# A change to a kernel

A Trainium2 kernel in raw Bass. Each change is traced through the code before it is run; then its result is given, and at the end why.

## The inputs

From the reference program:

~~~python
D_MODEL = 1024
BATCH = 1
SEQ = 1024
DEPTH = 1
GRID_W = 64
CTX_LEN = 256
RET_HEADS = 4
RET_DV = D_MODEL // (2 * RET_HEADS)
RET_DK = RET_DV // 2
HG_HEADS = 4
HG_DV = D_MODEL // (2 * HG_HEADS)
HG_DK = HG_DV
RET_QK_W = RET_HEADS * RET_DK
RET_V_W = RET_HEADS * RET_DV
HG_K_W = HG_HEADS * HG_DK
HG_V_W = HG_HEADS * HG_DV
PROJ_WIDTHS = (RET_QK_W, RET_QK_W, RET_V_W, RET_V_W, HG_K_W, HG_K_W, HG_K_W, HG_V_W, HG_V_W)
PROJ_W = sum(PROJ_WIDTHS)
CHUNK = 64
ROPE_BASE = 10000.0
EPS = 1e-6
N_EXPERTS = 32
TOP_K = 4
D_FF = D_MODEL
SWIGLU_LIMIT = 7.0
SWIGLU_ALPHA = 1.702
MOE_BLOCK = 128
kernel_name = "hybrid_retention_hgrn2_moe_dit"
_drawn_inputs = setup_inputs
def setup_inputs(seed: int = 0) -> dict:
    key = jax.random.key(seed)
    ks = jax.random.split(key, 20)
    f32 = jnp.float32
    sd = D_MODEL ** -0.5
    nrm = lambda k, s: jax.random.normal(k, s, f32)
    return {
        "x": nrm(ks[0], (BATCH, SEQ, D_MODEL)),
        "c": nrm(ks[1], (BATCH, D_MODEL)),
        "ctx": nrm(ks[2], (BATCH, CTX_LEN, D_MODEL)),
        "c_ctx": nrm(ks[3], (D_MODEL,)),
        "w_ada": nrm(ks[4], (DEPTH, D_MODEL, 6 * D_MODEL)) * sd,
        "b_ada": nrm(ks[5], (DEPTH, 6 * D_MODEL)) * 0.02,
        "norm_mix_w": 1.0 + 0.02 * nrm(ks[6], (DEPTH, D_MODEL)),
        "norm_ffn_w": 1.0 + 0.02 * nrm(ks[7], (DEPTH, D_MODEL)),
        "w_in": nrm(ks[8], (DEPTH, D_MODEL, PROJ_W)) * sd,
        "w_out": nrm(ks[9], (DEPTH, D_MODEL, D_MODEL)) * sd,
        "hg_lb": nrm(ks[10], (DEPTH + 1, 2, HG_K_W)) * 0.5,
        "hg_norm_w": 1.0 + 0.02 * nrm(ks[11], (DEPTH, HG_DV)),
        "router_w": nrm(ks[12], (DEPTH, D_MODEL, N_EXPERTS)) * sd,
        "router_b": nrm(ks[13], (DEPTH, N_EXPERTS)) * 0.01,
        "w1": nrm(ks[14], (DEPTH, N_EXPERTS, D_MODEL, 2 * D_FF)) * sd,
        "b1": nrm(ks[15], (DEPTH, N_EXPERTS, 2 * D_FF)) * 0.02,
        "w2": nrm(ks[16], (DEPTH, N_EXPERTS, D_FF, D_MODEL)) * (D_FF ** -0.5),
        "b2": nrm(ks[17], (DEPTH, N_EXPERTS, D_MODEL)) * 0.02,
        "norm_final_w": 1.0 + 0.02 * nrm(ks[18], (D_MODEL,)),
    }
def setup_inputs(seed=0):
    import zlib
    import numpy as np
    out = dict(_drawn_inputs(seed))
    spreads = {}
    factors = {'hg_lb': 2.714,
     'hg_norm_w': 2.982,
     'router_b': 2.855,
     'b1': 6.587,
     'b2': 8.0,
     'norm_final_w': 2.874}
    for name, (base, spread) in spreads.items():
        noise = np.random.default_rng([zlib.crc32(name.encode()), seed]).standard_normal(out[name].shape)
        drawn = base * np.exp(spread * noise) if base else spread * noise
        out[name] = jnp.asarray(drawn.astype(out[name].dtype))
    for name, factor in factors.items():
        out[name] = (out[name] * factor).astype(out[name].dtype)
    return out
~~~

## The kernel

This version passes the check below. Parts that the changes do not touch are left out, as marked.

~~~python
from contextlib import ExitStack
from itertools import accumulate
import numpy as np
import concourse.bass as bass
from concourse import mybir
F32 = mybir.dt.float32
F32R = mybir.dt.float32r
U32 = mybir.dt.uint32
I32 = mybir.dt.int32
ALU = mybir.AluOpType
ACT = mybir.ActivationFunctionType
AX = mybir.AxisListType
P = 128
D = 1024
KT = D // P
CTX, SEQ = 256, 1024
CT, LT = CTX // P, SEQ // P
NT = CT + LT
N = CTX + SEQ
HEADS = 4
# ... lines 21 to 23 left out
NE = 32
TOPK = 4
# ... lines 26 to 28 left out
PARTS = SEQ // CAP
UNITS = NE + TOPK * SEQ // CAP
SLOTS = 4
WSLOT = 2048
PIECES, RING = 12, 4
SBUF_TOP = 229344
LEVELS = [64, 32, 16, 8, 4, 2, 1]
FINE = LEVELS[2:]
# ... lines 37 to 71 left out
class Steps:
    def __init__(self, engine, sem, base=0):
        self.engine, self.sem, self.base, self.n = engine, sem, base, 0
# ... lines 75 to 78 left out
    def wait(self, n=None):
        self.engine.wait_ge(self.sem, self.base + (self.n if n is None else n))
# ... lines 81 to 83 left out
class Machine:
    def __init__(self, nc, ctx):
        self.nc, self.ctx, self.sem_ctx, self.sems = nc, ctx, ctx, []
    def sb(self, name, shape, dt=F32):
        return self.ctx.enter_context(self.nc.sbuf_tensor(name, shape, dt))
    def sb_twice(self, name, shape):
        at = -(-self.nc.sbuf_base // 32) * 32
        x = self.sb(name, shape)
        return x, self.nc.alloc_sbuf_tensor_at(name + "_r", shape, F32R, offset=at)
    def ps(self, name, shape=(P, 512), dt=F32):
        return self.ctx.enter_context(self.nc.psum_tensor(name, list(shape), dt))
    def sem(self, name):
        self.sems.append(self.sem_ctx.enter_context(self.nc.semaphore(name)))
# ... lines 97 to 106 left out
def modulate(nc, m, dram, keep):
    with ExitStack() as ctx:
# ... lines 109 to 176 left out
        def _(act):
# ... lines 178 to 187 left out
            for i in range(NT):
# ... lines 189 to 193 left out
                act.activation(rstd[:, i:i + 1], ms[:, i:i + 1], ACT.Sqrt, scale=1.0 / D, bias=eps[:]).then_inc(root_ready, 1)
# ... lines 195 to 202 left out
        def _(v):
# ... lines 204 to 242 left out
            bias = cols[:, 0:16]
# ... lines 244 to 287 left out
    at = h * P + (O_ZF, O_ZB, O_HQ)[i]
# ... lines 289 to 292 left out
def hgrn2(nc, m, dram, keep):
    with ExitStack() as ctx:
        t = Machine(nc, ctx).stage(keep)
        HT = LT // 2
# ... lines 297 to 303 stand in the diff
        EARLY_FIRST = 2
        row_of = lambda x: NT - EARLY + (x + EARLY - 4) % EARLY
        slots, slots_r, uT, ulo, uhi, ident = keep["slots"], keep["slots_r"], keep["uT"], keep["uT_r"], keep["uhi"], keep["ident"]
        AN = CTX + HN
# ... lines 308 to 318 stand in the diff
        last_sig = at("h_last_sig", SEQ, B_at, F32)
        early_at = -(-nc.sbuf_base // 32) * 32
        kdec = [t.sb(f"h_kdec{d}", [P, N]) for d in range(2)]
        ktok0 = t.sb("h_ktok", [P, NT, P])
        ktok = [ktok0[:], kdec[0][:].rearrange("p (i n) -> p i n", n=P)]
        scan = t.sb("h_scan", [P, HN])
# ... lines 325 to 336 stand in the diff
        first_end = nc.sbuf_base
        st = [t.sb(f"h_st{i}", [P, P]) for i in range(2)]
        picked = t.sb("h_picked", [P, NF, FB])
        middle = t.sb("h_middle", [P, 2, 2, LT])
# ... lines 341 to 371 left out
        cumulated ahead_set middles keys_ready exped totals dec_ready turned ktok_ready u_done states lev_sum lev_sub lev_exp lev_mul lev_ready s_done
        picked st_ready o_done squared mean_ready root_ready o_ready early_high early_low rows_done rows_taken""".split()
        S = {x: t.sem("h_" + x) for x in names}
# ... lines 375 to 380 stand in the diff
        def chunk_used(e, n):
            h, i = divmod(n, 3)
# ... lines 383 to 401 left out
        def key_pieces(h, d):
            return (keyA[d][:], slice(0, AN)), (keyB[h % 2][d][:], slice(AN, N))
        def cum_pieces(h):
            return (cumA[:], slice(0, AN)), (cumB[h % 2][:], slice(AN, N))
        def ahead_pieces(h):
            return tuple((x[:].rearrange("p (i n) -> p i n", n=STEP), part) for x, part in ((aheadA, slice(0, AN)), (aheadB[h % 2], slice(AN, N))))
        def latent_key(h, d, half):
            return keyB[h % 2][d][:] if half else keyA[d][:, CTX:]
        def latent_cum(h, half):
            return cumB[h % 2][:] if half else cumA[:, CTX:]
# ... lines 412 to 417 stand in the diff
            return last_sig[:] if h == HEADS - 1 else kdec[1][:, 0:SEQ]
        def gate_bank(x):
            return ps[x % 4] if x < LT else pj[x % 2]
        def view(x, hl):
            return x.rearrange("p (b f n) -> p b f n", f=2, n=hl)
        @block.sync
        def _(sp):
# ... lines 425 to 461 left out
            sp.dma_start(nw[:], dram["hg_norm_w"].to_broadcast((P, P))).then_inc(S["const_in"], 16)
# ... lines 463 to 491 left out
        def _(pe):
# ... lines 493 to 509 left out
            def turned_products(h, i, chunk, a, z):
# ... lines 511 to 515 left out
                hi, lo = Whi[c % 2], Wlo[c % 2]
# ... lines 517 to 525 left out
            def queries(h, j):
                turned_products(h, 6 + j, 2, CTX + j * 512, CTX + (j + 1) * 512).then_inc(S["q_done"], 1)
# ... lines 528 to 545 left out
            def early_rows(x):
                if x < 2:
                    pe.wait_ge(S["q_ready"], 2 * HEADS - 1 + x)
                else:
                    pe.wait_ge(S["rows_taken"], x - 1)
                tok = slice(row_of(x) * P, (row_of(x) + 1) * P)
                out = pj[x % 2]
                for k in range(KT):
                    half, c = k // KH, slice(k % KH * 512, (k % KH + 1) * 512)
                    if x == 0 and k % KH == 0:
                        pe.wait_ge(S["early_low"], half + 1)
                    pe.matmul(out[:], uhi[:, k, tok], early_hi[half][:, c], start=(k == 0), stop=False)
                    pe.matmul(out[:], uhi[:, k, tok], slots_r[half][:, c], start=False, stop=False)
                    mm = pe.matmul(out[:], ulo[:, k, tok], early_hi[half][:, c], start=False, stop=(k == KT - 1))
                mm.then_inc(S["rows_done"], 1)
            def turn_keys(h, n):
                d, g = divmod(n, 3)
                pe.wait_ge(S["dec_ready"], 6 * h + 2 * d + 2)
                if n == 0:
                    pe.wait_ge(S["states"], 2 * (LT + 1) * h)
# ... lines 566 to 584 left out
            def scores(h, j):
                half, i = divmod(j, HT)
                out = ps[j % 4]
                if j >= 4:
                    pe.wait_ge(S["picked"], 2 * (LT * h + j - 3))
                elif j == 0:
# ... lines 591 to 598 stand in the diff
                        for key_at, query_at in ((a, a + hl), (a + hl, a)):
                            pe.matmul(out[key_at:key_at + hl, query_at:query_at + hl], wk[:, l, i * P + key_at:i * P + key_at + hl],
                                      wq[:, l, i * P + query_at:i * P + query_at + hl], start=True, stop=True)
                for r in range(NF):
                    for a in range(0, P, FB):
                        c = slice(i * P + a, i * P + a + FB)
                        mm = pe.matmul(out[a:a + FB, P + r * FB:P + (r + 1) * FB], wk[:, r + 2, c], wq[:, r + 2, c], start=True, stop=True)
                mm.then_inc(S["s_done"], 1)
            def output(h, j):
                n = LT * h + j
                if j == 0:
                    pe.wait_ge(S["dec_ready"], 6 * h + 6)
                    pe.wait_ge(S["states"], 2 * (LT + 1) * (h + 1))
                pe.wait_ge(S["picked"], 2 * n + 1)
                pe.wait_ge(S["st_ready"], n + 1)
                if j == HT:
                    pe.wait_ge(S["o_ready"], LT * h + HT)
# ... lines 616 to 648 left out
            for h in range(HEADS):
                more = h + 1 < HEADS
# ... lines 651 to 691 left out
        def _(act):
# ... lines 693 to 700 left out
            def high_chunk(n):
                act.wait_ge(w_in[n % 2], 16 * (n // 2 + 1))
                act.activation(Whi[n % 2], W[n % 2], ACT.Copy).then_inc(S["cw_high"], 1)
# ... lines 704 to 720 left out
            def copy_z(h, i):
                d, j = divmod(i, 3)
# ... lines 723 to 731 stand in the diff
                for d in range(2):
                    act.wait_ge(S["z_copied"], 6 * h + 3 * d + 3)
# ... lines 734 to 740 stand in the diff
                    act.wait_ge(S["z_sig"], 4 * h + 2 * d + 2)
                    for (x, _), (to, _), (ahead, _) in zip(key_pieces(h, d), cum_pieces(h), ahead_pieces(h)):
                        act.activation(ahead[:, :, 1:STEP] if d else to, tiles(x) if d else x, ACT.Ln, scale=bound[:, h, d, 1:2], bias=bound[:, h, d, 0:1]).then_inc(S["logf"], 1)
            def key_decays(h):
                act.wait_ge(S["cumulated"], 6 * h + 3)
                act.wait_ge(S["u_done"], 6 * h)
                for x, part in cum_pieces(h):
                    for i, to in enumerate(range(part.start, part.stop, P)):
                        k = act.activation(kdec[0][:, to:to + P], tiles(x)[:, i], ACT.Exp, scale=-1.0, bias=tiles(x)[:, i, P - 1:P])
# ... lines 750 to 752 left out
                for x, part in ahead_pieces(h):
                    act.activation(tiles(kdec[1][:, part]), x[:, :, 0:P], ACT.Exp).then_inc(S["exped"], 1)
            def query_decays(h):
                act.wait_ge(S["o_done"], LT * h)
                for half in range(2):
                    act.activation(qdec[0][:, half * HN:(half + 1) * HN], latent_cum(h, half), ACT.Exp).then_inc(S["exped"], 1)
# ... lines 759 to 763 left out
            def totals(h):
                for x, part in cum_pieces(h):
                    act.activation(total[:, 0, part.start // P:part.stop // P], tiles(x)[:, :, P - 1], ACT.Exp).then_inc(S["totals"], 1)
                for x, part in ahead_pieces(h):
                    act.activation(total[:, 1, part.start // P:part.stop // P], x[:, :, P], ACT.Exp).then_inc(S["totals"], 1)
            def query_sig(h, j):
                act.wait_ge(S["q_done"], 2 * h + j + 1)
                act.wait_ge(S["s_done"], LT * h)
# ... lines 772 to 777 left out
                act.activation(ktok[d][:, 4 * g:4 * g + m_, :], tb[n % 2][:, 0:m_ * P].rearrange("p (i n) -> p i n", i=m_), ACT.Copy).then_inc(S["ktok_ready"], 1)
            def gate_sig(h):
# ... lines 780 to 826 stand in the diff
                for j in range(half * HT, half * HT + HT):
                    if h or j:
                        act.wait_ge(S["squared"], LT * h + j)
                    act.activation(sq[:], po[:, (j % HT) * P:(j % HT + 1) * P], ACT.Square, accum_out=ms[:, j:j + 1]).then_inc(S["squared"], 1)
# ... lines 831 to 864 left out
            for n in range(2, 6):
                output_gate(4 + n)
                turned_keys(0, n)
# ... lines 868 to 896 stand in the diff
                    query_sig(h + 1, 0)
                elif EARLY > EARLY_FIRST + 3:
                    early_rows(EARLY - 1)
                roots(h, 1)
                if more:
                    query_sig(h + 1, 1)
                    if h + 2 < HEADS:
                        high_chunk(3 * h + 6)
                    query_decays(h + 1)
                    totals(h + 1)
                    for n in range(6):
                        turned_keys(h + 1, n)
                        levels(h + 1, 0, ((), (0,), (), (1,), (), (2,))[n])
                    if h + 2 == HEADS:
# ... lines 911 to 932 stand in the diff
            def gates(h):
                g.wait_ge(S["g_sig"], h + 1)
                g.tensor_tensor(gate_row, gate_tanh(h), gate_row, ALU.mult).then_inc(S["gate_part"], 1)
                g.wait_ge(S["gate_part"], h + 1)
                g.tensor_tensor(gate, gate, nw[:].unsqueeze(1).to_broadcast((P, LT, P)), ALU.mult).then_inc(S["gate_ready"], 1)
            def roots(h, half):
                x = ms[:, half * HT:(half + 1) * HT]
                g.wait_ge(S["squared"], LT * h + (half + 1) * HT)
# ... lines 941 to 943 left out
            t.clear_stale(g)
            g.wait_ge(S["const_in"], 64)
# ... lines 946 to 959 stand in the diff
        @block.vector
        def _(v):
# ... lines 962 to 974 left out
            def low_chunk(n):
                v.wait_ge(S["cw_high"], n + 1)
                v.tensor_tensor(Wlo[n % 2], W[n % 2], Whi[n % 2].bitcast(F32), ALU.subtract).then_inc(S["cw_low"], 1)
# ... lines 978 to 1006 left out
            def middles(h, d):
                v.wait_ge(S["cumulated"], 6 * h + 3 * d + 3)
                for half in range(2):
                    c = (latent_ahead(h, half) if d else tiles(latent_cum(h, half)))[:, :, HALF_TILE - 1 + d]
                    v.tensor_scalar(middle[:, h % 2, d, half * HT:(half + 1) * HT], c, -1.0, None, ALU.mult).then_inc(S["middles"], 1)
# ... lines 1012 to 1016 left out
                    v.tensor_tensor(kdec[d][:, part], kdec[d][:, part], x, ALU.mult).then_inc(S["dec_ready"], 1)
            def decayed_queries(h, d):
# ... lines 1019 to 1039 stand in the diff
                v.wait_ge(S["o_done"], LT * h)
                if h == 0:
                    v.wait_ge(S["g_done"], LT)
                v.wait_ge(S["u_done"], 6 * h + 3 * d + 3)
                U = lambda i: ups[3 * d + i // 4][:, (i % 4) * P:(i % 4 + 1) * P]
                x, a = state[d], total[:, d, :]
                s.link(v.tensor_copy(x[:, LT, :], U(d)))
                first, order = (0, range(LT - 1)) if d == 0 else (LT - 1, range(LT - 1, 0, -1))
                s.link(v.scalar_tensor_tensor(x[:, first, :], x[:, LT, :], a[:, 1 - d:2 - d], U(1 - d), ALU.mult, ALU.add))
                for j in order:
                    to = j + 1 if d == 0 else j - 1
                    s.link(v.scalar_tensor_tensor(x[:, to, :], x[:, j, :], a[:, CT + j:CT + j + 1], U(CT + j), ALU.mult, ALU.add))
                assert s.n == LT + 1
            def pick(h, j):
                n = LT * h + j
                v.wait_ge(S["s_done"], n + 1)
                if n:
                    v.wait_ge(S["st_ready"], n)
                if n >= 2:
                    v.wait_ge(S["o_done"], n - 1)
                v.tensor_tensor(st[j % 2][:], ps[j % 4][:, 0:P], far[:], ALU.mult).then_inc(S["picked"], 1)
                v.tensor_tensor(picked[:], ps[j % 4][:, P:P + NF * FB].rearrange("p (r n) -> p r n", r=NF), masks[:], ALU.mult).then_inc(S["picked"], 1)
                v.wait_ge(S["picked"], 2 * n + 2)
                v.tensor_reduce(near[j % 2][:], picked[:].rearrange("p r n -> p n r"), AX.X, ALU.add).then_inc(S["st_ready"], 1)
            def finish(h, half):
                v.wait_ge(S["root_ready"], 2 * h + half + 1)
                v.wait_ge(S["gate_ready"], h + 1)
                for j in range(half * HT, half * HT + HT):
                    v.scalar_tensor_tensor(gate[:, j, :], po[:, (j % HT) * P:(j % HT + 1) * P], ms[:, j:j + 1], gate[:, j, :], ALU.mult, ALU.mult).then_inc(S["o_ready"], 1)
# ... lines 1069 to 1091 left out
            for h in range(-1, HEADS):
                now, more = h >= 0, h + 1 < HEADS
                if now:
                    if h == 0:
                        low_chunk(3)
                    pick(h, 0)
# ... lines 1098 to 1111 stand in the diff
                if h == 0:
                    v.wait_ge(S["g_done"], 2 * LT)
                    set_ahead(aheadB[1])
                if now:
                    pick(h, HT + 1)
                    pick(h, HT + 2)
                if more:
# ... lines 1119 to 1121 left out
                if more:
# ... lines 1123 to 1129 left out
                    if now:
# ... lines 1131 to 1133 left out
                        if h + 2 < HEADS:
                            low_chunk(3 * h + 6)
# ... lines 1136 to 1139 left out
                    for l in range(NL):
                        level(h + 1, 0, l)
# ... lines 1142 to 1150 stand in the diff
def load_row_weights(sp, dram, keep, n, half):
    i = (2 * n + half) % SLOTS
    w = dram["w_in"][0].rearrange("(k p) n -> p k n", p=P)[:, half * (KT // 2):(half + 1) * (KT // 2), ROW_JOBS[n]:ROW_JOBS[n] + 512]
    sp.dma_start(keep["slots"][i][:].rearrange("p (k n) -> p k n", k=KT // 2), w).then_inc(keep["p_w_in"][i], 16)
def project_retention(nc, m, dram, keep):
    with ExitStack() as ctx:
# ... lines 1157 to 1171 left out
        S = {x: t.sem("p_" + x) for x in names}
# ... lines 1173 to 1243 left out
        def _(act):
# ... lines 1245 to 1248 left out
            for n, (to, first, end) in enumerate(JOBS):
                if n == 2:
                    act.wait_ge(S["row_summed"], 1)
                for i in range(first, end):
# ... lines 1253 to 1258 left out
                    if n < 2:
                        act.activation(to[:, i - first, :], pb[x % 4][:], ACT.Copy).then_inc(S["taken"], 1)
                    else:
                        act.activation(to[:, i - first, :], pb[x % 4][:], ACT.Sigmoid).then_inc(S["g_sig"], 1)
# ... lines 1263 to 1318 left out
def retention(nc, m, dram, keep):
    with ExitStack() as ctx:
# ... lines 1321 to 1339 left out
        S = {x: t.sem("r_" + x) for x in names}
# ... lines 1341 to 1351 left out
        def _(pe):
# ... lines 1353 to 1374 left out
            def scores(h, g):
# ... lines 1376 to 1381 left out
                mm.then_inc(S["s_done"], 1)
# ... lines 1383 to 1402 left out
            for h in range(HEADS):
                more = h + 1 < HEADS
# ... lines 1405 to 1419 left out
        def _(act):
# ... lines 1421 to 1434 left out
            def turned_qk(h):
                for g in range(2):
                    act.wait_ge(S["qk_turned"], 2 * h + g + 1)
                    if h >= 2:
                        act.wait_ge(S["s_done"], 2 * (h - 1))
# ... lines 1440 to 1447 left out
            def roots(h, g):
# ... lines 1449 to 1458 left out
                act.activation(x, x, ACT.Sqrt, scale=1.0 / P, bias=eps[:]).then_inc(S["root_ready"], 1)
# ... lines 1460 to 1480 left out
        def _(v):
            c = Steps(v, S["dve"])
            def states(h):
                s_ = state[h % 2]
                v.wait_ge(S["u_done"], h * 3 + 3)
                if h >= 2:
                    v.wait_ge(S["o_done"], 2 * (h - 1))
                U = lambda b, i: pu[i // 4][b * RDK:(b + 1) * RDK, (i % 4) * P:(i % 4 + 1) * P]
                X = lambda b, j: s_[b * RDK:(b + 1) * RDK, j, :]
                g0, g1 = dcol[0:RDK, h, 4:5], dcol[RDK:, h, 4:5]
                c.did(v.tensor_copy(X(0, LT), U(0, 0)))
                c.link(v.tensor_copy(X(1, LT), U(1, 1)))
                c.did(v.scalar_tensor_tensor(X(0, 0), X(0, LT), g0, U(0, 1), ALU.mult, ALU.add))
                c.link(v.scalar_tensor_tensor(X(1, LT - 1), X(1, LT), g1, U(1, 0), ALU.mult, ALU.add))
                for j in range(LT - 1):
                    n = LT - 1 - j
                    c.did(v.scalar_tensor_tensor(X(0, j + 1), X(0, j), g0, U(0, CT + j), ALU.mult, ALU.add))
                    x = v.scalar_tensor_tensor(X(1, n - 1), X(1, n), g1, U(1, CT + n), ALU.mult, ALU.add)
                    c.link(x)
                v.sem_inc(S["states_ready"], 1)
            def masked(h, g):
                v.wait_ge(S["s_done"], 2 * h + g + 1)
                if h >= 2:
                    v.wait_ge(S["o_done"], 2 * (h - 2) + g + 1)
                v.tensor_tensor(st[h % 2][:, 4 * g:4 * g + 4, :], ps[:].rearrange("p (i n) -> p i n", i=4), decay[:, h].unsqueeze(1).to_broadcast((P, 4, P)), ALU.mult).then_inc(S["st_ready"], 1)
# ... lines 1506 to 1523 left out
def route(nc, m, dram, keep):
    with ExitStack() as ctx:
# ... lines 1526 to 1535 left out
        base = t.sb("o_base", [P, NE])
# ... lines 1537 to 1556 left out
        pick = t.sb("o_pick", [P, LT, TOPK, NE])
# ... lines 1558 to 1563 left out
        more = t.sb("o_more", [NE, 3, PARTS])
# ... lines 1565 to 1568 left out
        py = [t.ps(f"o_py{j}", [P, 2, 512]) for j in range(2)]
# ... lines 1570 to 1574 left out
        S = {n: t.sem("o_" + n) for n in names}
# ... lines 1576 to 1580 left out
        yo, bias = keep["yo"], keep["bias"]
# ... lines 1582 to 1585 left out
        def _(sp):
# ... lines 1587 to 1590 left out
            for n, dst in enumerate((g1, shift, scale)):
                sp.dma_start(dst[:], dram["ada_rows"][:, n * D:(n + 1) * D].to_broadcast((P, D))).then_inc(S["const_in"], 16)
            sp.dma_start(fw[:], dram["norm_ffn_w"].to_broadcast((P, D))).then_inc(S["const_in"], 16)
# ... lines 1594 to 1596 left out
            sp.dma_start(rb[:], dram["router_b"].to_broadcast((P, NE))).then_inc(S["const_in"], 16)
# ... lines 1598 to 1721 left out
        def _(act):
# ... lines 1723 to 1726 left out
            def root(i):
# ... lines 1728 to 1732 left out
                act.activation(ms[i % 2][:], ms[i % 2][:], ACT.Sqrt, scale=1.0 / D, bias=eps[:]).then_inc(S["root_ready"], 1)
            def exponents(i):
                act.wait_ge(S["top_ready"], i + 1)
                act.activation(ex[:, i, :], ex[:, i, :], ACT.Exp).then_inc(S["exped"], 1)
# ... lines 1737 to 1747 left out
            for i in range(LT):
# ... lines 1749 to 1756 left out
                if i == 2:
                    act.wait_ge(S["bias_in"], 16 * 4)
                    act.activation(bias[:], yo[:].rearrange("p b n -> p (b n)"), ACT.Copy).then_inc(S["bias_high"], 1)
# ... lines 1760 to 1771 left out
        def _(v):
# ... lines 1773 to 1808 left out
            def choose(i):
# ... lines 1810 to 1814 left out
                v.tensor_tensor(ex[:, i, :], top[:, i, 0:TOPK], top[:, i, 0:1].to_broadcast((P, TOPK)), ALU.subtract).then_inc(S["top_ready"], 1)
# ... lines 1816 to 1848 left out
            for i in range(LT):
# ... lines 1850 to 1861 left out
                if i in (2, 3):
                    rows = slice((2 * i - 3) * NE, (2 * i - 2) * NE)
                    v.tensor_tensor(bias[rows], yo[rows].rearrange("p b n -> p (b n)"), bias[rows].bitcast(F32), ALU.subtract).then_inc(S["bias_ready"], 1)
# ... lines 1865 to 1880 left out
            v.tensor_reduce(n_parts[:], more[:, 0, :], AX.X, ALU.add).then_inc(S["unit_step"], 1)
# ... lines 1882 to 1921 left out
    at = SBUF_TOP
    for name, tiles in (("rqk", NT), ("rv", NT), ("rg", LT)):
# ... lines 1924 to 1931 left out
    at = SBUF_TOP
# ... lines 1933 to 1935 left out
        return nc.alloc_sbuf_tensor_at(name, shape, dt, offset=at)
# ... lines 1937 to 1946 left out
        to = raw[:].rearrange("p (k n) -> p k n", k=KT // 2)
    else:
        w = w[:, 2 * (i - 8):2 * (i - 8) + 2, :]
        to = raw[:].rearrange("p (k n) -> p k n", k=2)
    sp.dma_start(to, w).then_inc(keep["w_in"][i], 16)
def experts(nc, m, dram, keep):
    with ExitStack() as ctx:
# ... lines 1954 to 1956 left out
        more = [t.sb_twice(f"e_slot{i}", [P, WSLOT]) for i in range(SLOTS, PIECES)]
        raw = keep["slots"] + [x[0] for x in more]
        wlo = keep["slots_r"] + [x[1] for x in more]
        whi, yo, bias = keep["whi"], keep["yo"], keep["bias"]
# ... lines 1961 to 1979 left out
        S = {n: t.sem("e_" + n) for n in names}
# ... lines 1981 to 1983 left out
        FIRST, GROUPS = 2, 8
# ... lines 1985 to 2002 left out
        def _(sp):
# ... lines 2004 to 2006 left out
            sp.dma_start(g2[:], dram["ada_rows"][:, 3 * D:].to_broadcast((P, D))).then_inc(S["const_in"], 16)
# ... lines 2008 to 2022 left out
            sp.dma_start(raw[3][:, 0:D], dram["norm_final_w"].rearrange("(a n) -> a n", a=1).to_broadcast((P, D))).then_inc(keep["nw_in"], 16)
# ... lines 2024 to 2027 left out
        def _(g):
            def load_lists(u):
                at = g.value_load(U[0:1, bass.ds(u + 3 * UNITS, 1)], min_val=0, max_val=NE * SEQ - CAP)
                g.dma_start(lists[:], dram["lists"][bass.ds(at, CAP), :].rearrange("(b p) c -> p b c", p=P)).then_inc(lists_in, 16)
# ... lines 2032 to 2075 left out
        def _(pe):
# ... lines 2077 to 2089 left out
            with pe.Fori(0, n_units) as u:
                cnt = count_of(pe, u)
                base = u * GROUPS + FIRST
                def body(nb):
                    def bank_free(g):
                        pe.wait_ge(S["lo_made"], base + (AFTER[nb][g - 2] if g >= 2 else 0))
# ... lines 2096 to 2119 left out
                    def turned_products(i, rows):
                        out = by_column(acc[ACC_OF[i // 2]])
                        for c in range(4):
                            for k in range(KH):
                                w = slice(k * 512 + c * P, k * 512 + (c + 1) * P)
                                kk = i % 2 * KH + k
                                first = rows == "high" and i % 2 == 0 and k == 0 and c % 2 == 0
# ... lines 2127 to 2139 left out
                    def first_pair():
# ... lines 2141 to 2144 left out
                        for i in range(2):
                            pe.wait_ge(S["wlo_made"], u * PIECES + (i + 1))
                            pe.wait_ge(S["hi_made"], base + i + 1)
                            turned_products(i, "high")
                        for i in range(2):
                            pe.wait_ge(S["lo_made"], base + i + 1)
# ... lines 2151 to 2170 left out
                    pe.wait_ge(S["lo_made"], base)
# ... lines 2172 to 2185 left out
                    pe.wait_ge(S["lo_made"], base + AFTER[nb][ACT_GROUP[nb][0]])
# ... lines 2187 to 2191 left out
                    pe.wait_ge(S["lo_made"], base + AFTER[nb][ACT_GROUP[nb][1]])
# ... lines 2193 to 2196 left out
        def _(act):
# ... lines 2198 to 2203 left out
            def high_part(to, k4, b, g, count, step):
                act.wait_ge(S["turned"], count)
                act.activation(to[:, 4 * k4:4 * k4 + 4, b * P:(b + 1) * P], tb[g % 2][:].rearrange("p (k n) -> p k n", k=4), ACT.Copy).then_inc(S["hi_made"], step)
            for r in range(FIRST):
                high_part(xhi, r, 0, r, r + 1, 1)
            with act.Fori(0, n_units) as u:
                cnt = count_of(act, u)
                base = u * GROUPS + FIRST
# ... lines 2212 to 2250 left out
        def _(v):
# ... lines 2252 to 2262 left out
            def pick(u):
                v.tensor_copy(pick1[0:2 * NE], own[0:2 * NE, bass.ds(u, 1)].to_broadcast((2 * NE, P))).then_inc(S["pick_ready"], 1)
                v.tensor_copy(pick2[2 * NE:], own[2 * NE:, bass.ds(u, 1)].to_broadcast((2 * NE, P))).then_inc(S["pick_ready"], 1)
                v.tensor_copy(bcol[:], keep["b1T"][:, :, bass.ds(expert_of(v, u), 1)].rearrange("p c e -> p (c e)")).then_inc(S["bcol_ready"], 1)
# ... lines 2267 to 2275 left out
            with v.Fori(0, n_units) as u:
                cnt = count_of(v, u)
                base = u * GROUPS + FIRST
# ... lines 2279 to 2283 left out
                def body(nb):
                    def part(to, hi, k4, b, g):
                        low_part(to, hi, k4, b, g, base + AFTER[nb][g], STEP[nb][g])
                    def act_part(hf):
# ... lines 2288 to 2290 left out
                        else:
                            at = (slice(None), slice(4 * hf, 4 * hf + 4), slice(None))
                            v.wait_ge(S["hi_made"], base + AFTER[nb][g])
# ... lines 2294 to 2307 left out
                    def linear(hf):
# ... lines 2309 to 2311 left out
                        v.wait_ge(S["lo_made"], base + (AFTER[nb][ACT_GROUP[nb][0]] if hf else 0))
# ... lines 2313 to 2467 left out
~~~

## The check

Each version is built for the chip and then run in the instruction-level simulator with its race detector on. The run must end, and the outputs must be finite and agree with the reference within bounds. A version can fail by a data race, a semaphore race, a deadlock, NaN or inf, wrong values, a read of memory that it has not written, or a refusal by the build. The simulator fills memory that was never written with NaN and refuses most reads of bytes that still belong to an earlier tile.

## Change 1, to the kernel above

~~~diff
--- before.py
+++ after.py
@@ -297,7 +297,8 @@
         HALF_TILE = LEVELS[0]
         HN = HT * P
         NL = len(LEVELS)
-        DIFF = 8 * (NL - 1)
+        QT, QN = HT // 2, HT // 2 * P
+        DIFF = 4 * (NL - 1)
         NF, FB = len(FINE), 2 * FINE[0]
         KH = KT // 2
         GROUPS, PAIR = 8, 2 * P
@@ -308,11 +309,13 @@
         at = lambda name, size, offset, dt=F32R: nc.alloc_sbuf_tensor_at(name, [P, size], dt, offset=offset)
         STEP = P + 1
         A_at = keep["rqk_at"] - 64
-        keyA = [at(f"h_keyA{d}", AN, A_at + 4 * AN * d, F32) for d in range(2)]
+        bothA = at("h_keyA", 2 * AN, A_at, F32)
+        keyA = [bothA[:, d * AN:(d + 1) * AN] for d in range(2)]
         cumA = at("h_cumA", AN, A_at + 8 * AN, F32)
         aheadA = at("h_aheadA", AN // P * STEP, A_at + 12 * AN, F32)
         B_at = A_at + 12 * AN + 4 * (AN // P * STEP) + 8
-        keyB = [[at(f"h_keyB0{d}", HN, B_at + 4 * HN * d, F32) for d in range(2)]]
+        bothB = [at("h_keyB0", 2 * HN, B_at, F32)]
+        keyB = [[bothB[0][:, d * HN:(d + 1) * HN] for d in range(2)]]
         cumB = [at("h_cumB0", HN, B_at + 8 * HN, F32)]
         aheadB = [at("h_aheadB0", HT * STEP, B_at + 12 * HN, F32)]
         assert B_at + 12 * HN + 4 * HT * STEP <= keep["rqk_at"] + 4 * NT * HEADS * P
@@ -325,12 +328,13 @@
         early_hi = [at(f"h_early{i}", WSLOT, early_at + 4 * WSLOT * i) for i in range(2)]
         keep["early_hi"] = early_hi
         wk_at = nc.sbuf_base
-        wk = t.sb("h_wk", [P, NL + 1, HN])
-        wq_at = nc.sbuf_base
-        wq = t.sb("h_wq", [P, NL, HN])
+        wkq = t.sb("h_wkq", [P, 2 * NL + 1, HN])
+        wk, wq = wkq[:, 0:NL + 1], wkq[:, NL + 1:]
+        wq_at = wk_at + 4 * (NL + 1) * HN
         first_at = nc.sbuf_base
         state = [t.sb(f"h_state{d}", [P, LT + 1, P]) for d in range(2)]
-        keyB.append([t.sb(f"h_keyB1{d}", [P, HN]) for d in range(2)])
+        bothB.append(t.sb("h_keyB1", [P, 2 * HN]))
+        keyB.append([bothB[1][:, d * HN:(d + 1) * HN] for d in range(2)])
         cumB.append(t.sb("h_cumB1", [P, HN]))
         aheadB.append(t.sb("h_aheadB1", [P, HT * STEP]))
         first_pad = t.sb("h_pad", [P, PAIR])
@@ -375,6 +379,7 @@
         v_out = [t.sem(f"h_v_out{i}") for i in range(4)]
         g_out = [t.sem(f"h_g_out{i}") for i in range(2)]
         gw_in = [t.sem(f"h_gw_in{i}") for i in range(2)]
+        COPY_AT = [[4, 8, 10, 12, 13], [5, 7, 10, 13]]
         RNG = [(0, CTX), (CTX, CTX + 512), (CTX + 512, N)]
         assert nc.sbuf_base <= A_at
         block = ctx.enter_context(nc.Block())
@@ -412,6 +417,19 @@
         def latent_ahead(h, half):
             x = ahead_pieces(h)[half][0]
             return x[:, :, 0:P] if half else x[:, CT:, 0:P]
+        def quarter(c):
+            return slice(c % 2 * QN, (c % 2 + 1) * QN)
+        def cum_of(h, c):
+            return tiles(latent_cum(h, c // 2)[:, quarter(c)])
+        def ahead_of(h, c):
+            return latent_ahead(h, c // 2)[:, c % 2 * QT:(c % 2 + 1) * QT]
+        def key_of_blocks(h, c, hl):
+            first = latent_key(h, 0, c // 2)[:, quarter(c)]
+            size = HN if c >= 2 else AN
+            return bass.AP(first.tensor, first.offset, [first.ap[0], (size + hl, 2), (2 * hl, QN // (2 * hl)), (1, hl)])
+        def levels_free(e, h, c):
+            if LT * h + QT * (c - 1) > 0:
+                e.wait_ge(S["s_done"], LT * h + QT * (c - 1))
         def tiles(x):
             return x.rearrange("p (i n) -> p i n", n=P)
         def gate_tanh(h):
@@ -591,8 +609,8 @@
                     pe.wait_ge(S["states"], 2 * (LT + 1) * h + LT + 1)
                 elif j == 3:
                     pe.wait_ge(S["states"], 2 * (LT + 1) * (h + 1))
-                if i == 0:
-                    pe.wait_ge(S["lev_ready"], 2 * h + half + 1)
+                if j % QT == 0:
+                    pe.wait_ge(S["lev_ready"], 4 * h + j // QT + 1)
                 pe.matmul(out[:, 0:P], wk[:, NL, i * P:(i + 1) * P], q[:, j * P:(j + 1) * P], start=True, stop=True)
                 for l, hl in enumerate(LEVELS[:2]):
                     for a in range(0, P, 2 * hl):
@@ -723,9 +741,9 @@
                 a, z = RNG[j]
                 act.wait_ge(S["z_done"], 6 * h + i + 1)
                 if j < 2 and h:
-                    act.wait_ge(S["lev_ready"], 2 * h - 1)
+                    act.wait_ge(S["lev_ready"], 4 * h - 2)
                 elif h >= 2:
-                    act.wait_ge(S["lev_ready"], 2 * h - 2)
+                    act.wait_ge(S["lev_ready"], 4 * h - 4)
                 to = keyA[d][:, a:z] if j < 2 else keyB[h % 2][d][:]
                 act.activation(to, pj[i % 2][:, 0:z - a], ACT.Copy).then_inc(S["z_copied"], 1)
             def logs(h):
@@ -734,7 +752,7 @@
                     for x, _ in key_pieces(h, d):
                         act.activation(x, x, ACT.Sigmoid).then_inc(S["z_sig"], 1)
                 if h:
-                    act.wait_ge(S["lev_sub"], DIFF * (h - 1) + DIFF // 2)
+                    act.wait_ge(S["lev_sub"], DIFF * (4 * h - 2))
                 if h == 1:
                     gates_out(act, 2 * LT)
                 for d in range(2):
@@ -780,47 +798,47 @@
                 act.wait_ge(S["g_in"], 16 * (h + 1))
                 act.wait_ge(S["turned"], 6 * (h + 1))
                 if h == HEADS - 1:
-                    act.wait_ge(S["lev_ready"], 2 * h)
+                    act.wait_ge(S["lev_ready"], 4 * h)
                 act.activation(gate_tanh(h), gate_row, ACT.Tanh, scale=0.5).then_inc(S["g_tanh"], 1)
                 act.wait_ge(S["g_tanh"], h + 1)
                 act.activation(gate_tanh(h), gate_tanh(h), ACT.Copy, scale=0.5, bias=0.5).then_inc(S["g_sig"], 1)
             def early_rows(x):
                 act.wait_ge(S["rows_done"], x + 1)
                 if x == 0:
-                    act.wait_ge(S["lev_ready"], 2 * (HEADS - 1))
-                    act.wait_ge(S["lev_sub"], DIFF * (HEADS - 1))
+                    act.wait_ge(S["lev_ready"], 4 * (HEADS - 1))
+                    act.wait_ge(S["lev_sub"], DIFF * 4 * (HEADS - 1))
                     act.wait_ge(S["gate_part"], HEADS)
                 if row_of(x) < NT - 4:
-                    act.wait_ge(S["lev_ready"], 2 * HEADS - 1)
-                    act.wait_ge(S["lev_sub"], DIFF * (HEADS - 1) + DIFF // 2)
+                    act.wait_ge(S["lev_ready"], 4 * HEADS - 2)
+                    act.wait_ge(S["lev_sub"], DIFF * (4 * HEADS - 2))
                 act.activation(keep["rqk"][:, row_of(x), :], pj[x % 2][:], ACT.Copy).then_inc(S["rows_taken"], 1)
-            def first_level(h, half):
-                act.wait_ge(S["s_done"], LT * h + half * HT)
+            def first_level(h, c):
+                levels_free(act, h, c)
                 act.wait_ge(S["middles"], 4 * (h + 1))
-                if h == 0 and half == 0:
+                if h == 0 and c < 2:
                     act.wait_ge(S["v_done"], NT)
                     values_out(act)
-                fwd = latent_cum(h, half).rearrange("p (i f n) -> p i f n", f=2, n=HALF_TILE)
-                bwd = latent_ahead(h, half).rearrange("p i (f n) -> p i f n", f=2)
-                k4, q4 = view(wk[:, 0, :], HALF_TILE), view(wq[:, 0, :], HALF_TILE)
-                for i in range(HT):
-                    mf, mb = fwd[:, i, 0, HALF_TILE - 1:HALF_TILE], bwd[:, i, 1, 0:1]
+                fwd = cum_of(h, c).rearrange("p i (f n) -> p i f n", f=2)
+                bwd = ahead_of(h, c).rearrange("p i (f n) -> p i f n", f=2)
+                k4, q4 = view(wk[:, 0, quarter(c)], HALF_TILE), view(wq[:, 0, quarter(c)], HALF_TILE)
+                for i in range(QT):
+                    mf, n = fwd[:, i, 0, HALF_TILE - 1:HALF_TILE], c * QT + i
                     act.activation(k4[:, i, 0], fwd[:, i, 0], ACT.Exp, scale=-1.0, bias=mf)
-                    k = act.activation(k4[:, i, 1], bwd[:, i, 1], ACT.Exp, bias=middle[:, h % 2, 1, half * HT + i:half * HT + i + 1])
+                    k = act.activation(k4[:, i, 1], bwd[:, i, 1], ACT.Exp, bias=middle[:, h % 2, 1, n:n + 1])
                 k.then_inc(S["lev_exp"], 1)
-                for i in range(HT):
-                    mf, mb = fwd[:, i, 0, HALF_TILE - 1:HALF_TILE], bwd[:, i, 1, 0:1]
+                for i in range(QT):
+                    mb, n = bwd[:, i, 1, 0:1], c * QT + i
                     act.activation(q4[:, i, 0], bwd[:, i, 0], ACT.Exp, scale=-1.0, bias=mb)
-                    k = act.activation(q4[:, i, 1], fwd[:, i, 1], ACT.Exp, bias=middle[:, h % 2, 0, half * HT + i:half * HT + i + 1])
+                    k = act.activation(q4[:, i, 1], fwd[:, i, 1], ACT.Exp, bias=middle[:, h % 2, 0, n:n + 1])
                 k.then_inc(S["lev_exp"], 1)
-            def levels(h, half, which):
+            def levels(h, c, which):
                 for l in which:
                     if l == 0:
-                        first_level(h, half)
+                        first_level(h, c)
                         continue
-                    act.wait_ge(S["lev_sub"], DIFF * h + half * DIFF // 2 + 4 * l)
-                    for x in (wk, wq):
-                        act.activation(x[:, l, :], x[:, l, :], ACT.Exp).then_inc(S["lev_exp"], 1)
+                    act.wait_ge(S["lev_sub"], DIFF * (4 * h + c) + 4 * l)
+                    x = wkq[:, l:2 * NL + 1:NL + 1, quarter(c)]
+                    act.activation(x, x, ACT.Exp).then_inc(S["lev_exp"], 1)
             def roots(h, half):
                 act.wait_ge(S["o_done"], LT * h + (half + 1) * HT)
                 act.wait_ge(S["o_ready"], LT * h)
@@ -868,29 +886,33 @@
                 levels(0, 0, (n - 2,))
             for x in range(10, 2 * LT):
                 output_gate(x)
-                if x < 12:
-                    levels(0, 0, ((4,), (5, 6))[x - 10])
+                levels(0, x // 12, ((4,), (5, 6), (0, 1), (2, 3), (4, 5), (6,))[x - 10])
             high_chunk(3)
             gate_sig(0)
             for h in range(HEADS):
                 more = h + 1 < HEADS
                 if more:
                     high_chunk(3 * h + 4)
-                    for i in range(2):
-                        copy_z(h + 1, i)
+                    if h:
+                        for i in range(2):
+                            copy_z(h + 1, i)
                 else:
                     for x in range(EARLY_FIRST):
                         early_rows(x)
-                for l in range(NL):
-                    levels(h, 1, (l,))
-                    if l == 3:
+                for n in range(2 * NL):
+                    levels(h, 2 + n // NL, (n % NL,))
+                    if n == 7:
                         roots(h, 0)
-                    if more and l in (0, 1, 3, 5):
-                        copy_z(h + 1, (2, 3, None, 4, None, 5)[l])
-                    elif not more and l in (1, 3, 5):
-                        early_rows(EARLY_FIRST + l // 2)
-                    if more and l == 4:
-                        high_chunk(3 * h + 5)
+                    if more:
+                        if n in COPY_AT[h > 0]:
+                            copy_z(h + 1, COPY_AT[h > 0].index(n) + (2 if h else 0))
+                        if h and n == 11:
+                            high_chunk(3 * h + 5)
+                    elif n in (4, 9, 12):
+                        early_rows(EARLY_FIRST + (4, 9, 12).index(n))
+                if more and h == 0:
+                    copy_z(1, 5)
+                    high_chunk(5)
                 if more:
                     logs(h + 1)
                     key_decays(h + 1)
@@ -911,22 +933,23 @@
                         high_early(0)
                         high_early(1)
                     levels(h + 1, 0, range(3, NL))
+                    levels(h + 1, 1, range(NL))
                     gate_sig(h + 1)
         @block.gpsimd
         def _(g):
-            def levels(h, half, which):
-                g.wait_ge(S["s_done"], LT * h + half * HT)
-                if h == 0 and half == 0:
+            def levels(h, c, which):
+                levels_free(g, h, c)
+                if h == 0 and c < 2:
                     g.wait_ge(S["v_done"], NT)
                     values_out(g)
                 for l in which:
                     hl = LEVELS[l]
                     nb = P // (2 * hl)
                     by_tile = lambda x: x.rearrange("p i (b f n) -> p i b f n", f=2, n=hl)
-                    fwd, bwd = by_tile(tiles(latent_cum(h, half))), by_tile(latent_ahead(h, half))
-                    k4, q4 = by_tile(tiles(wk[:, l, :])), by_tile(tiles(wq[:, l, :]))
-                    mf = fwd[:, :, :, 0, hl - 1:hl].to_broadcast((P, HT, nb, hl))
-                    mb = bwd[:, :, :, 1, 0:1].to_broadcast((P, HT, nb, hl))
+                    fwd, bwd = by_tile(cum_of(h, c)), by_tile(ahead_of(h, c))
+                    k4, q4 = by_tile(tiles(wk[:, l, quarter(c)])), by_tile(tiles(wq[:, l, quarter(c)]))
+                    mf = fwd[:, :, :, 0, hl - 1:hl].to_broadcast((P, QT, nb, hl))
+                    mb = bwd[:, :, :, 1, 0:1].to_broadcast((P, QT, nb, hl))
                     for out, x, y in ((k4[:, :, :, 0], mf, fwd[:, :, :, 0]), (k4[:, :, :, 1], bwd[:, :, :, 1], mb),
                                       (q4[:, :, :, 0], mb, bwd[:, :, :, 0]), (q4[:, :, :, 1], fwd[:, :, :, 1], mf)):
                         g.tensor_tensor(out, x, y, ALU.subtract).then_inc(S["lev_sub"], 1)
@@ -946,14 +969,17 @@
             g.wait_ge(S["power_set"], 1)
             for h in range(-1, HEADS):
                 if h >= 0:
-                    levels(h, 1, range(1, NL))
+                    levels(h, 2, range(1, NL))
+                    levels(h, 3, range(1, 2))
                     roots(h, 0)
+                    levels(h, 3, range(2, NL))
                 if h + 1 < HEADS:
                     g.wait_ge(S["cumulated"], 6 * h + 12)
-                    levels(h + 1, 0, range(1, 3))
+                    levels(h + 1, 0, range(1, 5))
                     if h >= 0:
                         roots(h, 1)
-                    levels(h + 1, 0, range(3, NL))
+                    levels(h + 1, 0, range(5, NL))
+                    levels(h + 1, 1, range(1, NL))
                     gates(h + 1)
                 else:
                     roots(h, 1)
@@ -1019,21 +1045,25 @@
                 v.wait_ge(S["exped"], 6 * h + 5 + d)
                 v.wait_ge(S["q_ready"], 2 * h + 2)
                 v.tensor_tensor(qdec[d], qdec[d], q, ALU.mult).then_inc(S["dec_ready"], 1)
-            def level(h, half, l):
-                lo, hl = half * HN, LEVELS[l]
-                k0, k1 = (latent_key(h, d, half) for d in range(2))
-                at = 4 * NL * h + half * 2 * NL
+            def level(h, c, l):
+                half, hl, at = c // 2, LEVELS[l], quarter(c)
+                base = (NL + 1) * (4 * h + c)
                 if l == 0:
-                    v.wait_ge(S["s_done"], LT * h + half * HT)
-                    if h == 0 and half == 0:
+                    levels_free(v, h, c)
+                    if h == 0 and c < 2:
                         v.wait_ge(S["v_done"], NT)
-                    v.tensor_tensor(wk[:, NL, :], k0, k1, ALU.add).then_inc(S["lev_sum"], 1)
-                k4 = view(wk[:, l, :], hl)
-                v.wait_ge(S["lev_exp"], at + 2 * l + 1)
-                v.tensor_tensor(k4[:, :, 0], k4[:, :, 0], view(k0, hl)[:, :, 0], ALU.mult).then_inc(S["lev_mul"], 1)
-                v.tensor_tensor(k4[:, :, 1], k4[:, :, 1], view(k1, hl)[:, :, 1], ALU.mult).then_inc(S["lev_mul"], 1)
-                v.wait_ge(S["lev_exp"], at + 2 * l + 2)
-                v.tensor_tensor(wq[:, l, :], wq[:, l, :], q[:, lo:lo + HN], ALU.mult).then_inc(S["lev_ready" if l == NL - 1 else "lev_mul"], 1)
+                    k0, k1 = (latent_key(h, d, half)[:, at] for d in range(2))
+                    v.tensor_tensor(wk[:, NL, at], k0, k1, ALU.add).then_inc(S["lev_sum"], 1)
+                v.wait_ge(S["lev_exp"], base + (l + 2 if l else 1))
+                if l < 2:
+                    k4 = view(wk[:, l, at], hl)
+                    for d in range(2):
+                        v.tensor_tensor(k4[:, :, d], k4[:, :, d], view(latent_key(h, d, half)[:, at], hl)[:, :, d], ALU.mult).then_inc(S["lev_mul"], 1)
+                else:
+                    k4 = wk[:, l, at].rearrange("p (b f n) -> p f b n", f=2, n=hl)
+                    v.tensor_tensor(k4, k4, key_of_blocks(h, c, hl), ALU.mult).then_inc(S["lev_mul"], 1)
+                v.wait_ge(S["lev_exp"], base + l + 2)
+                v.tensor_tensor(wq[:, l, at], wq[:, l, at], q[:, c * QN:(c + 1) * QN], ALU.mult).then_inc(S["lev_ready" if l == NL - 1 else "lev_mul"], 1)
             def states(h, d):
                 s = Steps(v, S["states"], 2 * (LT + 1) * h + (LT + 1) * d)
                 v.wait_ge(S["totals"], 4 * h + 4)
@@ -1098,14 +1128,18 @@
                     pick(h, 1)
                     if more:
                         low_chunk(3 * h + 4)
-                    pick(h, 2)
-                    pick(h, 3)
                     for l in range(NL):
-                        level(h, 1, l)
-                        if l == 4:
+                        level(h, 2, l)
+                        if l in (1, 3):
+                            pick(h, 2 + l // 2)
+                    for l in range(NL):
+                        level(h, 3, l)
+                        if l == 2:
                             finish(h, 0)
-                        if l == 5 and more:
+                        if l == 5 and h and more:
                             low_chunk(3 * h + 5)
+                    if h == 0:
+                        low_chunk(5)
                     pick(h, HT)
                 if more:
                     cumulate(h + 1, 0)
@@ -1142,9 +1176,10 @@
                         if l == 4 and h + 2 == HEADS:
                             low_early(0)
                             low_early(1)
-                        if l == NL - 2:
-                            states(h + 1, 0)
+                    states(h + 1, 0)
                     states(h + 1, 1)
+                    for l in range(NL):
+                        level(h + 1, 1, l)
                 else:
                     finish(h, 1)
 ROW_JOBS = [O_RQ, O_RV, O_RG]
~~~

### Trace

**Step 1. The hunks in order.**
- Constants: QT = 2 tiles, QN = 256; DIFF falls from 48 per head half-pair formula to 4·6 = 24 per quarter.
- Buffers: key pairs become views of `bothA` and `bothB`; `wk` and `wq` become views of `wkq` [P, 15, 512].
- `COPY_AT` and helpers `quarter`, `cum_of`, `ahead_of`, `key_of_blocks`, `levels_free`.
- PE `scores`: waits `lev_ready` per quarter.
- ACT `copy_z`, `logs`, `gate_sig`, `early_rows`: rescaled counts. `first_level`, `levels`: quarters, one Exp for key and query.
- ACT main loop: levels, copies, chunks and roots re-placed.
- GPSIMD `levels` and its order; DVE `level`, `pick`, `finish`, `low_chunk`, `states` order.

**Step 2. Addresses.** `bothA` holds 2·768 floats at `A_at`, the same bytes as the two old tensors, so `cumA` at `A_at + 8 * AN` still abuts it. `bothB[0]` fills 4096 bytes up to `cumB0`. `wkq` has 15·512·4 = 30720 bytes = 16384 + 14336, and `wq_at = wk_at + 4 * 8 * 512` equals the old start, a multiple of 32 beyond the first. `wq[:, l]` is row 8 + l. Nothing moves.

**Step 3. The joint Exp operand.** `wkq[:, l:2 * NL + 1:NL + 1, quarter(c)]` is rows l, l+8 under a bound of 15. For l = 1 that is 1 and 9; for l = 6, 6 and 14. Two rows each time, shape [P, 2, 256], in SBUF, partition in dim 0. Rows 0 and 8 are left to `first_level`, and row 7, the sum, is never exponentiated.

**Step 4. Does `key_of_blocks` pair each block with the right direction?** The output order is (f, b, n). f = 1 must read key 1 at column 2·hl·b + hl. The AP steps `size + hl` for f, with size 768 for c < 2 and 512 otherwise, which are the distances between the two keys. At l = 6, hl = 1: f step 769, b step 2 count 128, n count 1. The last element stays inside key 1's quarter. Three free dims and one partition dim; no later dim crosses a partition, which the Trainium skill (SBUF page) demands. Tuples stand beside `first.ap[0]` in the list; the constructor's acceptance of that is not printed.

**Step 5. Counts of `lev_sub` and `lev_exp`.** GPSIMD makes 4 per level, 6 levels: 24 a quarter. ACT waits `DIFF * (4 * h + c) + 4 * l`: level 1 of quarter 0 at 4, level 6 at 24, quarter 1 level 1 at 28. `lev_exp` gets 2 from `first_level` and 1 from each of six others, 8 = NL + 1. DVE waits base+1 then base+2 at l = 0, base+3 at l = 1, base+8 at l = 6. Each agrees.

The order of quarters must match on ACT. For head 0, n = 2..5 gives levels 0..3 of quarter 0; x = 10, 11 gives 4, 5, 6; `x // 12` is 1 for 12..15, giving 0..6 of quarter 1. Later heads run 0, 1, then 2, 3. GPSIMD and DVE use the same order.

**Step 6. Is a slot of `wkq` overwritten while PE reads it?** Quarter c uses column slot c % 2, last used by c−2. `levels_free` waits `LT * h + QT * (c - 1)`: c = 2 waits 8h+2, c = 3 waits 8h+4, c = 0 of head 1 waits 6 (quarter 2 of head 0 scored), c = 1 waits 8. All three writers call it. PE reads columns i·P with i = j % 4, so j = 4, 5 read slot 0 after `lev_ready` 4h+3. `lev_ready` rises once per quarter. For head 0 both c = 0 and c = 1 wait `v_done`, closing the older tenants of those bytes as before.

**Step 7. Reuse of keys and logs.** `copy_z` of A waits `4 * h - 2`: quarters 0 and 1 of the previous head. B waits `4 * h - 4`, all of head h−2. `logs` waits 24·(4h−2) subs, protecting `cumA` and `aheadA`; ACT's own reads, earlier in its queue, are covered by its `z_sig` wait before the `Ln`. `gate_sig(3)` writes `last_sig` over `bothB[0]` after 12, when head 2 is finished. `early_rows` waits 12 and 14, matching the old 6 and 7 halves. Closed.

**Step 8. Do moved `states` strand a wait?** DVE now issues all of `level(h+1, 0)`, both `states`, then `level(h+1, 1)`, whose `levels_free` asks for s_done 8(h+1). `states` already waits `o_done` for all of head h, so those scores have run. `scores` j = 0 asks `lev_ready` 4h+1 and states, both earlier on DVE. No loop.

**Step 9. A cycle through `roots(h, 0)`?** ACT waits four outputs at n = 7. Those need picks 0..3; DVE issues picks 2 and 3 after levels 1 and 3 of quarter 2, which need only ACT n ≤ 3. Their scores need `lev_ready` 4h+2, already given. GPSIMD does quarter 3 level 1 before its `roots`, enough for ACT n = 8; ACT n = 9 waits subs that follow GPSIMD `roots`, whose `squared` wait was fed at n = 7. `finish(h, 0)` sits after DVE level 2 of quarter 3, which needs ACT n = 9; no reverse dependence.

**Step 10. The moved copies.** If PE waits for the `pj` bank's copy, z3 waits copy 1, which for h = 0 is now at n = 8, behind roots; for h > 0 copy 3 at n = 7 follows roots, gating z5. A deadlock needs PE to issue z3 (or z5) before `output(h, 3)`. PE's main loop is left out, so this stays open. What can be inferred: the passing code put `finish(h, 0)` ahead of the half's `lev_ready`, so `scores(h, 4)` follows `output(h, 3)`; copy 5 also preceded level 6, so z5 precedes `scores(h, 4)`. Placing z3 to z5 between those two is consistent with all of it.

**Step 11. Chunk 5 in head 0.** ACT does `high_chunk(5)` after `copy_z(1, 5)`; DVE `low_chunk(5)` precedes `pick(0, 4)`. z5 precedes `scores(0, 4)` by step 10, so it does not need that pick. For h > 0, n = 11 lies between copies 4 and 5 as formerly.

**Step 12. Numerics of `first_level`.** `middle` is indexed by n = c·2 + i, covering 0..7 as written by `middles`; signs and biases are unchanged. GPSIMD's broadcast shape [P, 2, nb, hl] matches its operands.

**Step 13. Weighing.** No printed line yields a fault. The riskiest new access is `key_of_blocks`, closed by `(size + hl, 2)` against the adjacent halves of `bothA` and `bothB`. The remaining doubt is a deadlock from the later copies against the unprinted PE order. The forecast is a pass.

Verdict before the run: it passes the check (chance of passing: 77 in 100).

### Result

The version passed the check. It also gave the right result on a Trainium2 chip.

## Why change 1 passed

A near version read memory that it had not written, or went out of bounds:

~~~text
RuntimeError: Attempt to read data for sbuf tensor h_wkq_484 (id: 67) accessed memory that's potentially conflicting with
  - h_wk (line 88, 
~~~

From that version to this one:

~~~diff
--- before.py
+++ after.py
@@ -310,12 +310,12 @@
         STEP = P + 1
         A_at = keep["rqk_at"] - 64
-        keyA = [at(f"h_keyA{d}", AN, A_at + 4 * AN * d, F32) for d in range(2)]
-        bothA = at("h_bothA", 2 * AN + CTX + QN + 2 * FINE[0], A_at, F32)
+        bothA = at("h_keyA", 2 * AN, A_at, F32)
+        keyA = [bothA[:, d * AN:(d + 1) * AN] for d in range(2)]
         cumA = at("h_cumA", AN, A_at + 8 * AN, F32)
         aheadA = at("h_aheadA", AN // P * STEP, A_at + 12 * AN, F32)
         B_at = A_at + 12 * AN + 4 * (AN // P * STEP) + 8
-        keyB = [[at(f"h_keyB0{d}", HN, B_at + 4 * HN * d, F32) for d in range(2)]]
+        bothB = [at("h_keyB0", 2 * HN, B_at, F32)]
+        keyB = [[bothB[0][:, d * HN:(d + 1) * HN] for d in range(2)]]
         cumB = [at("h_cumB0", HN, B_at + 8 * HN, F32)]
-        bothB = [at("h_bothB0", 2 * HN + QN + 2 * FINE[0], B_at, F32)]
         aheadB = [at("h_aheadB0", HT * STEP, B_at + 12 * HN, F32)]
         assert B_at + 12 * HN + 4 * HT * STEP <= keep["rqk_at"] + 4 * NT * HEADS * P
@@ -329,14 +329,11 @@
         keep["early_hi"] = early_hi
         wk_at = nc.sbuf_base
-        wk = t.sb("h_wk", [P, NL + 1, HN])
-        wq_at = nc.sbuf_base
-        wq = t.sb("h_wq", [P, NL, HN])
-        wkq = nc.alloc_sbuf_tensor_at("h_wkq", [P, 2 * NL + 1, HN], F32, offset=wk_at)
-        assert wq_at == wk_at + 4 * (NL + 1) * HN
+        wkq = t.sb("h_wkq", [P, 2 * NL + 1, HN])
+        wk, wq = wkq[:, 0:NL + 1], wkq[:, NL + 1:]
+        wq_at = wk_at + 4 * (NL + 1) * HN
         first_at = nc.sbuf_base
         state = [t.sb(f"h_state{d}", [P, LT + 1, P]) for d in range(2)]
-        both_at = nc.sbuf_base
-        keyB.append([t.sb(f"h_keyB1{d}", [P, HN]) for d in range(2)])
-        bothB.append(at("h_bothB1", 2 * HN + QN + 2 * FINE[0], both_at, F32))
+        bothB.append(t.sb("h_keyB1", [P, 2 * HN]))
+        keyB.append([bothB[1][:, d * HN:(d + 1) * HN] for d in range(2)])
         cumB.append(t.sb("h_cumB1", [P, HN]))
         aheadB.append(t.sb("h_aheadB1", [P, HT * STEP]))
@@ -428,6 +425,7 @@
             return latent_ahead(h, c // 2)[:, c % 2 * QT:(c % 2 + 1) * QT]
         def key_of_blocks(h, c, hl):
-            x, size, lo = (bothB[h % 2], HN, c % 2 * QN) if c >= 2 else (bothA, AN, CTX + c % 2 * QN)
-            return x[:, lo:lo + 2 * (size + hl)].rearrange("p (f r) -> p f r", f=2)[:, :, 0:QN].rearrange("p f (b g n) -> p f b g n", g=2, n=hl)[:, :, :, 0]
+            first = latent_key(h, 0, c // 2)[:, quarter(c)]
+            size = HN if c >= 2 else AN
+            return bass.AP(first.tensor, first.offset, [first.ap[0], (size + hl, 2), (2 * hl, QN // (2 * hl)), (1, hl)])
         def levels_free(e, h, c):
             if LT * h + QT * (c - 1) > 0:
~~~

The easiest place to break was memory ownership under the joint Exp. It covers key row l and query row l + 8 in one access: `x = wkq[:, l:2 * NL + 1:NL + 1, quarter(c)]`. GPSIMD first writes both rows' differences through `wk` and `wq`.

This version allocates once, `wkq = t.sb("h_wkq", [P, 2 * NL + 1, HN])`, and derives `wk, wq = wkq[:, 0:NL + 1], wkq[:, NL + 1:]`. Writer and reader therefore name one tensor.

The near version kept `h_wk` and `h_wq` and laid a second tensor, `h_wkq`, over them with `alloc_sbuf_tensor_at`. The addresses agreed, as its assert demanded, yet the read was refused: `h_wkq` conflicts with `h_wk`. The refused read is likely the first joint Exp; the message names no instruction. The deciding rule comes from the message and the stated check: most reads of bytes still held by another tensor are refused, this one included.

The near version overlaid `bothA` and `bothB` on the key tensors in the same way, and `key_of_blocks` read through them. That read was not reached. Here `keyA` and `keyB` are slices of `bothA` and `bothB`, and the access pattern is built on `first.tensor`, so the names agree there too. Whether the near version would harm a chip was not run.

The trace in hindsight. Steps 1 and 2 came nearest to the deciding fact: step 1 records the keys, `wk` and `wq` as views, but step 2 goes on to compare only addresses. The near version's addresses also matched, so that comparison does not separate the two. Step 13 named `key_of_blocks` as riskiest and closed it by strides, without asking under which tensor name the bytes were written.

Step 4's doubt whether the tuple access pattern is accepted is settled by the pass. Step 10 rested on the left-out PE loop and an inferred place for the z products. Step 11 leaned on it. The pass shows no deadlock, though not that the inferred placement is the actual one. No second fault was named.

To carry over. When a change lets one instruction span what were separate buffers, check that the bytes it reads were written under the same allocated tensor, through views of it, because matching addresses of overlaid tensors do not satisfy this checker.
